# A change to a kernel

A Trainium2 kernel in Tile. Each change is traced through the code before it is run; then its result is given, and at the end why.

## The inputs

From the reference program:

~~~python
D_MODEL = 1024
BATCH = 1
SEQ = 256
DEPTH = 1
CHUNK = 64
Q_BLOCK = 128
EPS = 1e-6
NEG_INF = -1e30
N_ATTN_HEADS = 8
HEAD_DIM = D_MODEL // (2 * N_ATTN_HEADS)
V_HEAD_DIM = 2 * HEAD_DIM
QK_WIDTH = N_ATTN_HEADS * 2 * HEAD_DIM
ATTN_WIDTH = N_ATTN_HEADS * V_HEAD_DIM
D_RNN = (5 * D_MODEL) // 4
RNN_BLOCK = 64
N_RNN_BLOCKS = D_RNN // RNN_BLOCK
CONV_WIDTH = 4
RG_C = 8.0
N_BRANCH = 2
IN_SPLITS = (QK_WIDTH, 2 * QK_WIDTH, 2 * QK_WIDTH + ATTN_WIDTH,
             2 * QK_WIDTH + ATTN_WIDTH + D_RNN, 2 * QK_WIDTH + ATTN_WIDTH + 2 * D_RNN)
IN_COLS = 2 * QK_WIDTH + ATTN_WIDTH + 2 * D_RNN + N_BRANCH * D_MODEL
PEER_HEADS = 8
PEER_N_KEYS = 128
PEER_N_EXPERTS = PEER_N_KEYS ** 2
PEER_QDIM = 256
PEER_HALF = PEER_QDIM // 2
PEER_TOPK = 16
PEER_BLOCK = 128
N_HEADS = 8
HEAD_DIM_2 = 64
ATTN_WIDTH_2 = N_HEADS * HEAD_DIM_2
CONV_WIDTH_2 = D_MODEL // 2
CONV_KERNEL = 31
N_EXPERTS = 32
TOP_K = 4
D_EXPERT = D_MODEL
SWIGLU_LIMIT = 7.0
SWIGLU_ALPHA = 1.702
N_MOD = 6
def setup_inputs(seed=0):
    out = dict(first_inputs(seed))
    for name, value in second_inputs(seed + 1).items():
        if name != "x":
            out[name + "_2"] = value
    return out
def setup_inputs(seed=0):
    import zlib
    import numpy as np
    out = dict(_drawn_inputs(seed))
    spreads = {}
    factors = {'b_gate': 4.122,
     'q_norm_g': 2.845,
     'lambda_k2': 5.844,
     'b_rg_a': 7.416,
     'b_rg_x': 6.939,
     'b_ada_2': 2.706,
     'norm1_g_2': 7.014,
     'conv_b_2': 23.303,
     'conv_ln_g_2': 7.241,
     'conv_ln_b_2': 36.44,
     'b_router_2': 24.138,
     'b_exp_in_2': 27.671,
     'b_exp_out_2': 34.357,
     'norm2_g_2': 3.971}
    for name, (base, spread) in spreads.items():
        noise = np.random.default_rng([zlib.crc32(name.encode()), seed]).standard_normal(out[name].shape)
        drawn = base * np.exp(spread * noise) if base else spread * noise
        out[name] = jnp.asarray(drawn.astype(out[name].dtype))
    for name, factor in factors.items():
        out[name] = (out[name] * factor).astype(out[name].dtype)
    return out
~~~

## The kernel

This version passes the check below. Parts that the changes do not touch are left out, as marked.

~~~python
import heapq
import itertools
import math
from collections import deque
from contextlib import ExitStack
import concourse.bass as bass
import concourse.tile as tile
from concourse import mybir
from concourse._compat import with_exitstack
F32 = mybir.dt.float32
F32R = mybir.dt.float32r
U32 = mybir.dt.uint32
# ... lines 13 to 15 left out
OP = mybir.AluOpType
AX = mybir.AxisListType
PSUM = bass.MemoryType.PSUM
D = 1024
S = 256
NEG = -1e30
_COLS = [
# ... lines 23 to 33 left out
NCOLS = _n
MIX = (0.5, 1.5, 2, 2)
class Background:
# ... lines 37 to 40 left out
    def add(self, gen, delay=0.0):
        heapq.heappush(self.heap, (self.now + delay, self.n, gen))
        self.n += 1
    def step(self, us):
        self.now += us
        while self.heap and self.heap[0][0] <= self.now:
            _, n, gen = heapq.heappop(self.heap)
# ... lines 48 to 50 left out
    def drain(self):
        while self.heap:
            self.step(max(0.0, self.heap[0][0] - self.now))
# ... lines 54 to 63 left out
    def add(self, srcs, halves=2):
        self.todo.extend((s, halves) for s in srcs)
# ... lines 66 to 103 left out
def tile_kernel(ctx, tc, a, out, tap=None):
    nc = tc.nc
    tap = tap or (lambda name, t: None)
    ctx.enter_context(tc.manual_schedule())
    V, ACT, PE, GP = nc.vector, nc.scalar, nc.tensor, nc.gpsimd
    def pool(stack, name, bufs=1, space=None, side=None):
        kw = {}
        if space is not None:
            kw["space"] = space
        if side is not None:
            kw["side"] = side
        return stack.enter_context(tc.tile_pool(name=name, bufs=bufs, reuse_waits="tile", **kw))
    bg = Background()
    def products(ps, trios, start, stop):
        for n, (l, r) in enumerate(trios):
            PE.matmul(ps, l, r, start=start and n == 0, stop=stop and n == len(trios) - 1, skip_group_check=True)
        bg.step((0.107 if trios[0][1].shape[-1] <= 256 else 0.213) * len(trios))
    def by_channels(ps, w, act, start, stop, parts="hl"):
        (wh, wl), (ah, al) = w, act
        products(ps, [(wh, ah), (wh, al)] * ("h" in parts) + [(wl, ah)] * ("l" in parts), start, stop)
    def by_tokens(ps, act, w, start, stop, parts="hl"):
        (wh, wl), (ah, al) = w, act
        products(ps, [(ah, wh), (al, wh)] * ("h" in parts) + [(ah, wl)] * ("l" in parts), start, stop)
    def mm(ps, lhsT, rhs, start=True, stop=True):
        PE.matmul(ps, lhsT, rhs, start=start, stop=stop, skip_group_check=True)
    def kslice(kt):
        return slice(kt // 2 * 256 + kt % 2, kt // 2 * 256 + 256, 2)
    const = pool(ctx, "const")
    cols = const.tile([128, NCOLS], F32, name="cols")
    nc.scalar.dma_start(out=cols, in_=a["cols"])
    def col(name, i=0, n=1):
        o, w = _OFF[name]
        return cols[:, o + i:o + i + n]
    X = const.tile([128, 2, D], F32, name="X")
    for tt in range(2):
        nc.sync.dma_start(out=X[:, tt], in_=a["x"][tt * 128:(tt + 1) * 128])
    iota = const.tile([128, 128], F32, name="iota")
    GP.iota(iota, pattern=[[1, 128]], base=0, channel_multiplier=0, allow_small_or_imprecise_dtypes=True)
    diff = const.tile([128, 128], F32, name="diff")
    GP.iota(diff, pattern=[[1, 128]], base=0, channel_multiplier=-1, allow_small_or_imprecise_dtypes=True)
    ident = const.tile([128, 128], F32, name="ident")
    V.tensor_scalar(ident, diff, 0.0, None, op0=OP.is_equal)
    ones = const.tile([128, 128], F32, name="ones")
    V.memset(ones, 1.0)
    scr = const.tile([128, 2, 128], F32, name="scr")
    eps5 = const.tile([128, 1], F32, name="eps5")
# ... lines 150 to 155 stand in the diff
    stream.hip = pool(ws, "hi", 3)
    stream.lop = pool(ws, "lo", 2)
    w_in = a["w_in"]
    stream.add([w_in[cb, kh] for cb in range(15) for kh in range(2)])
    for nm, kt2 in (("w_br_attn", 4), ("w_br_rnn", 5), ("w_out", 4)):
        stream.add([a[nm][i] for i in range(kt2)])
    stream.add([a["w_peer_q"][cb, kh] for cb in range(4) for kh in range(2)])
    stream.add([a["peer_uT"][j] for j in range(64)])
    stream.add([a["peer_v"][j] for j in range(64)])
    for n in range(48):
        c = n // 16 * 2048 + n % 2 * 1024
        kt = n // 2 % 8
        stream.aside.append(a["w_ada_2"][kt * 128:(kt + 1) * 128, c:c + 1024])
# ... lines 169 to 173 left out
        stream.add([a[nm][i] for i in range(n2)])
    stream.load()
    def rsqrt(out, ms):
        GP.tensor_tensor(out=out, in0=ms, in1=nhalf.to_broadcast(list(ms.shape)), op=OP.pow)
    def power(pl, name, ms, n):
        r = pl.tile([128, n], F32, name=name)
        rsqrt(r, ms)
        return r
    def rms_rstd(src, pl, eps, junk):
        rs = []
        for tt in range(2):
            ss = pl.tile([128, 1], F32, name="ss")
            if tt:
                V.scalar_tensor_tensor(junk[1], src[:, 1], 1.0, src[:, 1], op0=OP.mult, op1=OP.mult, accum_out=ss)
            else:
                ACT.activation(junk[0], src[:, 0], AF.Square, accum_out=ss)
            V.tensor_scalar(ss, ss, 1.0 / D, eps, op0=OP.mult, op1=OP.add)
            rs.append(power(const, "rs%d" % tt, ss, 1))
            V.tensor_scalar(scr[:, tt], ident, rs[tt], None, op0=OP.mult)
        return rs
    def rotating(mem):
        n = {"ry": 0, "rj": 0}
        def tile(name):
            n[name] += 1
            o = 1024 * (name == "rj") + 512 * (n[name] % 2)
            return mem[:, o:o + 512]
        return tile
    def residual(banks, pl, eps, gain=None, scratch=None):
        scratch = scratch or (lambda n: pl.tile([128, 512], F32, name=n))
        rs = []
        ss = [pl.tile([128, 2], F32, name="ss2") for _ in range(2)]
        ys = list(banks)
        def mult(i):
            if gain is not None:
                ys[i] = scratch("ry")
                V.tensor_tensor(out=ys[i], in0=banks[i], in1=gain[:, i % 2 * 512:(i % 2 + 1) * 512], op=OP.mult)
        def add(i):
            x = X[:, i // 2, i % 2 * 512:(i % 2 + 1) * 512]
            V.tensor_tensor(out=x, in0=ys[i], in1=x, op=OP.add)
            ACT.activation(scratch("rj"), x, AF.Square, accum_out=ss[i // 2][:, i % 2:i % 2 + 1])
        def mean(tt):
            ms = pl.tile([128, 1], F32, name="ms")
            V.tensor_tensor(out=ms, in0=ss[tt][:, 0:1], in1=ss[tt][:, 1:2], op=OP.add)
            V.tensor_scalar(ms, ms, 1.0 / D, eps, op0=OP.mult, op1=OP.add)
            rs.append(power(const, "rs%d" % tt, ms, 1))
        def diag(tt):
            V.tensor_scalar(scr[:, tt], ident, rs[tt], None, op0=OP.mult)
        for f, n in ((mult, 0), (add, 0), (mult, 1), (add, 1), (mult, 2), (mean, 0), (add, 2), (mult, 3), (diag, 0),
                     (add, 3), (mean, 1), (diag, 1)):
            f(n)
        return rs
    def four_of(psS, psT, psO):
        s2 = psS.tile([128, 2, 512], F32, name="psS")
        return [s2[:, 0], s2[:, 1], psT.tile([128, 512], F32, name="psT"), psO.tile([128, 512], F32, name="psO")]
    def norm_T(src, tiles, put, rows=lambda kt: slice(kt * 128, (kt + 1) * 128)):
        ps = [p.tile([128, 512], F32, name=n) for p, n in tiles]
        for tt in range(2):
            for kt in range(8):
                mm(ps[kt % 4][:, kt // 4 * S + tt * 128:kt // 4 * S + (tt + 1) * 128], src[:, tt, rows(kt)], scr[:, tt],
                   kt < 4 and tt == 0, tt == 1)
            if tt == 0:
                stream.load()
                stream.ahead(1)
        for kt in range(8):
            put(kt, ps[kt % 4][:, kt // 4 * S:(kt // 4 + 1) * S])
            if kt == 1:
                stream.ahead(2, 2)
# ... lines 241 to 247 left out
    def wide_channels(banks, act, n):
        AH, AL = act
        for w, order in halves_of(n):
            for i, k, parts in order:
                hi, lo = w[k]
                for b in range(2):
                    c = slice((2 * i + b) * 128, (2 * i + b + 1) * 128)
                    by_channels(banks[i][:, b * S:(b + 1) * S], (hi[:, c], lo[:, c]), (AH[:, k], AL[:, k]),
                                k == 0 and b == 0, k == n - 1 and "l" in parts, parts)
    def tokens_product(banks, w, act, i, k, n, parts="hl"):
        tt, dh = divmod(i, 2)
# ... lines 259 to 269 stand in the diff
        stream.load()
        stream.ahead()
    def gated(ps, gate_):
        for i in range(4):
            m2 = gate_[:, 2 * i:2 * i + 2].rearrange("p b t -> p (b t)")
            V.tensor_tensor(out=m2, in0=ps[i], in1=m2, op=OP.mult)
            yield 1.2
    def mix(ps, gate_, other, mH, mL):
        n, m, H, L = [[t[:, 2 * i:2 * i + 2].rearrange("p b t -> p (b t)") for i in range(4)]
                      for t in (gate_, other, mH, mL)]
        def mult(i):
            V.tensor_tensor(out=n[i], in0=ps[i], in1=n[i], op=OP.mult)
            (GP if i else V).tensor_tensor(out=m[i], in0=m[i], in1=n[i], op=OP.add)
        def high(i):
            ACT.activation(H[i], m[i], AF.Copy)
# ... lines 285 to 302 left out
    def channels_half(ps, act, kg0, half, ktop):
        hi, lo = stream.next()
        AH, AL = act
        for b in range(4):
            for k in range(2):
                kg = kg0 + half * 2 + k
                c = slice(k * 512 + b * 128, k * 512 + (b + 1) * 128)
                by_channels(ps[b // 2][:, (b % 2) * S:(b % 2 + 1) * S], (hi[:, c], lo[:, c]), (AH[:, kg], AL[:, kg]),
                            kg == 0 and b % 2 == 0, kg == ktop)
    def tokens_half(ps, act, kg0, half, ktop):
        hi, lo = stream.next()
        AH, AL = act
        for k in range(2):
            kg = kg0 + half * 2 + k
            w = (hi[:, k * 512:(k + 1) * 512], lo[:, k * 512:(k + 1) * 512])
            for tt in range(2):
                t = slice(tt * 128, (tt + 1) * 128)
                by_tokens(ps[tt], (AH[:, kg, t], AL[:, kg, t]), w, kg == 0, kg == ktop)
    b1 = ExitStack()
    with b1:
        keep = pool(b1, "keep1")
        tmp = pool(b1, "tmp1", 2)
        small = pool(b1, "small1", 4)
        lin = pool(b1, "lin", 4, PSUM)
        psS = pool(b1, "psS", 1, PSUM)
        psT = pool(b1, "psT", 1, PSUM)
        psO = pool(b1, "psO", 1, PSUM)
        four = lambda: four_of(psS, psT, psO)
# ... lines 331 to 333 left out
        rs = rms_rstd(X, small, 1e-6, [qkv[:, 2, :D], qkv[:, 2, D:]])
# ... lines 335 to 348 left out
        GP.dma_start(out=lam, in_=a["lambdas"].partition_broadcast(128))
# ... lines 350 to 393 left out
        def qk_post(ps, which, hb4):
            qn, rr = [], []
            for tt in range(2):
                sq = tmp.tile([128, 512], F32, name="sq")
                ACT.activation(sq, ps[tt], AF.Square)
                ss = small.tile([128, 8], F32, name="qss")
                V.tensor_reduce(out=ss, in_=sq.rearrange("p (g d) -> p g d", d=64), axis=AX.X, op=OP.add)
                ms = small.tile([128, 8], F32, name="qms")
# ... lines 402 to 413 left out
            for tt in range(2):
# ... lines 415 to 417 left out
                ACT.activation(qT[which][:, hb4 * 4:(hb4 + 1) * 4, tt * 128:(tt + 1) * 128], pt, AF.Copy,
                               scale=col(("q_norm_g", "k_norm_g")[which]))
                yield 1.5
        def attention(h, tt):
# ... lines 422 to 433 left out
            for c in range(2):
                ACT.activation(e[:, c, :kl], ps[:, c, :kl], AF.Exp, scale=0.125, bias=m[:, c:c + 1],
                               accum_out=s[:, c:c + 1])
# ... lines 437 to 448 left out
            po = psO.tile([128, 512], F32, name="psO")
# ... lines 450 to 485 left out
            ps = [lin.tile([128, 512], F32, name="lin") for _ in range(2)]
# ... lines 487 to 496 left out
        sg = keep.tile([128, 16, S], F32, name="sg")
# ... lines 498 to 511 left out
                ps = psO.tile([128, 512], F32, name="psO")
# ... lines 513 to 519 left out
        def rnn_mid():
# ... lines 521 to 558 left out
            rHL.append((keep.tile([128, 10, S], F32R, name="Tt"), keep.tile([128, 10, S], F32R, name="At")))
# ... lines 560 to 567 left out
            ps = [lin.tile([128, 512], F32, name="lin") for _ in range(2)]
# ... lines 569 to 594 left out
        ps = [lin.tile([128, 512], F32, name="lin") for _ in range(4)]
        wide_channels(ps, rows[0], 8)
        bg.drain()
        tap("sg", sg)
        follow(gated(ps, sg[:, :8]))
        ps = four()
        wide_channels(ps, rHL[0], 10)
        mH = keep.tile([128, 8, S], F32R, name="hH")
        mL = keep.tile([128, 8, S], F32R, name="hL")
        follow(mix(ps, sg[:, 8:], sg[:, :8], mH, mL))
        ps = [lin.tile([128, 512], F32, name="lin") for _ in range(4)]
        wide_tokens(ps, (mH, mL), 8)
        rs = residual(ps, tmp, 1e-6, scratch=lambda n: tmp.tile([128, 512], F32, name="sq"))
    tap("xmid", X)
    b2 = ExitStack()
    with b2:
# ... lines 611 to 615 left out
        V.tensor_copy(out=iob, in_=iota[:, :, None].to_broadcast([128, 128, 4]))
# ... lines 617 to 621 left out
        lin = pool(us, "linu", 4, PSUM)
# ... lines 623 to 634 left out
        GP.dma_start(out=xd, in_=X)
        SK = qp.tile([128, 16, 128], F32, name="SK")
        GP.dma_start(out=SK, in_=a["sub_keysT"])
# ... lines 638 to 648 left out
        def routing(tt):
# ... lines 650 to 679 left out
            iF = rp.tile([128, 16, 16], F32, name="iF")
            V.tensor_copy(out=iF, in_=i16)
            pu = rp.tile([128, 2, 128], U32, name="pu")
# ... lines 683 to 698 left out
            for i in range(2):
                for hh in range(2):
                    r = slice(64 * hh, 64 * hh + 64)
                    eq = rp.tile([128, 64, 16], F32, name="eq")
# ... lines 703 to 721 left out
            ps = [lin.tile([128, 512], F32, name="lin") for _ in range(2)]
# ... lines 723 to 731 left out
            ps = lin.tile([128, 512], F32, name="lin")
# ... lines 733 to 757 left out
        def spread():
# ... lines 759 to 763 left out
            for t4 in range(S // 4):
# ... lines 765 to 777 left out
                if NA + j < 128:
                    ACT.activation(XB[:, j:, t], pj[:, NA + j:], AF.Copy)
# ... lines 780 to 791 left out
        ps = u_chunk()
        while scored[0] < 16:
            bg.step(0.5)
        qs.close()
        tap("sc", sc)
        xa = pool(b2, "xa")
        XA = xa.tile([128, NA, S], F32, name="XA")
# ... lines 799 to 802 left out
        bg.drain()
        tap("GT", GT)
# ... lines 805 to 808 left out
        gp_ = pool(gs, "gp", 2, side="right")
        slots.append([gp_.tile([128, 4, 128], F32, name=n, bufs=1) for n in ("Ag", "B")])
        def wsplit(j):
# ... lines 812 to 814 left out
            ACT.activation(wh, x_, AF.Copy)
# ... lines 816 to 818 left out
        bg.add(spread())
        for jp in range((128 - NA) // 2):
            ps = u_chunk()
            if 2 * jp + 2 == 128 - NA:
                bg.drain()
                gs.close()
                wp = pool(vs, "wp", 2)
                wx = {0: wsplit(0)}
            gelu(XB[:, 2 * jp:2 * jp + 2], ps)
        us.close()
        hbs.close()
        GP.dma_start(out=X, in_=xd)
        modp = pool(ctx, "modp", side="right")
        modr = modp.tile([128, 3, 512], F32, name="modr")
        GP.dma_start(out=modr, in_=a["b_ada_2"])
        mc = modp.tile([128, 4, 8], F32, name="mc")
        wr = modp.tile([128, 8, 32], F32, name="wr")
        g2p = modp.tile([128, 4, 2], F32, name="g2p")
        o2 = _OFF["norm2_g_2"][0]
# ... lines 838 to 845 stand in the diff
            i = 32 * ((v % 2) * 2 + half)
            return ident[:, i:i + 1], modr[:, v // 2]
        vp = pool(vs, "vp", 2, side="right")
        stream.wholep = pool(vs, "whole", 2)
        psV = pool(vs, "psV", 1, PSUM, side="right")
        acc = [[psV.tile([128, 512], F32, name="acc%d%d" % (tt, dh)) for dh in range(2)] for tt in range(2)]
        psC = pool(vs, "psC", 1, PSUM)
        psM = pool(vs, "psM", 1, PSUM)
        cs = vp.tile([128, 8], F32, name="cs", bufs=1)
        def silu_c():
            ACT.activation(cs, col("c_2", 0, 8), AF.Sigmoid)
            V.tensor_tensor(out=cs, in0=cs, in1=col("c_2", 0, 8), op=OP.mult)
            yield 0
        bg.add(silu_c(), 4)
        def mod_chunk(n):
            g, kt, h = n // 16, n // 2 % 8, n % 2
            acc_ = XA[:, 8 * g + 4 * h:8 * g + 4 * h + 4].rearrange("p j t -> p (j t)")
            raw, _ = stream.wholes.popleft()
# ... lines 864 to 867 left out
            if kt == 7 and h:
                bg.add(mod_rows(g), 2.5)
        def mod_rows(g):
            pm = psM.tile([128, 512], F32, name="psM")
            for q in range(4):
                part = XA[:, 8 * g + 2 * q:8 * g + 2 * q + 2].rearrange("p j t -> p (j t)")
                mm(pm[32 * q:32 * q + 32], ones[:, :32], part)
            yield 2.5
            V.tensor_tensor(out=modr[:, g], in0=pm, in1=modr[:, g], op=OP.add)
        def mod_columns():
            tap("modr", modr)
            pm_ = psC.tile([128, 3, 4, 4], F32, name="psC")
# ... lines 880 to 885 stand in the diff
            for j, gain in ((0, col("norm1_g_2", 0, 8)), (2, g2p.rearrange("p n j -> p (n j)"))):
                V.scalar_tensor_tensor(mc[:, j], mc[:, j], 1.0, gain, op0=OP.add, op1=OP.mult)
            yield 0
        def act(j, t):
            return [x_[:, t] for x_ in wx[j]]
        banks = [acc[tt][dh] for tt in range(2) for dh in range(2)]
        nmod = 0
        for w, order in halves_of(128):
            j = max(w)
            if j == 127:
                wx[127] = wsplit(127)
            else:
                wx = {j: wx[j], j + 1: wsplit(j + 1)}
            for i, k, parts in order:
                tokens_product(banks, w[k], act, i, k, 128, parts)
            if j >= 6:
                stream.load_aside()
            if stream.wholes and stream.age >= stream.wholes[0][1] + 3:
                mod_chunk(nmod)
                nmod += 1
                if nmod == 48:
                    bg.add(mod_columns(), 8)
        rs = residual(banks, vp, 1e-5, scratch=rotating(XA[:, 40:48].rearrange("p j t -> p (j t)")))
        vs.close()
    tap("x1", X)
    NE = 32
    C = 64
# ... lines 913 to 915 left out
    rings = [(pool(ctx, "ring1", RING1, side="right"), "w")] * RING1
# ... lines 917 to 927 left out
    def source(e, n, h, fixed):
        v, n = (w1v, n) if n < 4 else (w2v, n - 4)
        c = slice(0, 4 * D) if h is None else slice(2 * D * h, 2 * D * (h + 1))
        return v[e, n, :, c] if fixed else v[bass.ds(e, 1), n, :, c].rearrange("o p c -> p (o c)")
    def issue():
        p, n, h = chunks.popleft()
        if h is None:
            ring, name = rings[bigs[0] % (RING1 + RING2)]
            bigs[0] += 1
            w = ring.tile([128, 4 * D], F32, name=name)
        else:
            w = stream.rawp.tile([128, 2 * D], F32, name="raw")
# ... lines 940 to 944 left out
        issued.append((w, h))
# ... lines 946 to 949 left out
    def fetch(n):
        got = []
        while not got or got[-1][1] == 0:
            if not issued:
                issue()
            got.append(issued.popleft())
        w = 2 * D if n < 4 else D
        return [t[:, i:i + w] for t, _ in got for i in range(0, t.shape[-1], w)]
    def row(tiles, vec, dst):
        for half in range(2):
            i, r = mod_part(vec, half)
            p, name = tiles[half]
            pg = p.tile([128, 512], F32, name=name)
# ... lines 963 to 968 stand in the diff
        keep = pool(b3, "keep3")
        tmp = pool(b3, "tmp3", 2)
        small = pool(b3, "small3", 4)
        lin = pool(b3, "lin3", 4, PSUM)
        psS = pool(b3, "psS3", 1, PSUM)
        psT = pool(b3, "psT3", 1, PSUM)
        psO = pool(b3, "psO3", 1, PSUM)
        four = lambda: four_of(psS, psT, psO)
        hH = keep.tile([128, 8, S], F32R, name="hH")
        hL = keep.tile([128, 8, S], F32R, name="hL")
        sg = keep.tile([128, 16, S], F32, name="sg")
        def put3(kt, ps):
            ACT.activation(hH[:, kt], ps, AF.Identity, scale=mc[:, 0, kt:kt + 1], bias=mc[:, 1, kt:kt + 1])
            y = sg[:, kt % 4]
            V.tensor_scalar(y, ps, mc[:, 0, kt:kt + 1], mc[:, 1, kt:kt + 1], op0=OP.mult, op1=OP.add)
            (GP if kt > 1 else V).tensor_tensor(out=hL[:, kt], in0=y, in1=hH[:, kt].bitcast(F32), op=OP.subtract)
        norm_T(X, [(psT, "psT"), (psO, "psO"), (lin, "lin"), (lin, "lin")], put3)
        qk = keep.tile([128, 2, 4, S], F32, name="qk")
# ... lines 987 to 992 left out
        rowg = vt.rearrange("p a c -> p (a c)")
        z, e_, l_ = [sg[:, i] for i in range(3)]
        w_, F8 = sg[:, 12], sg[:, 13]
        nF8 = w_
        def setup2():
            V.memset(ap_[:, :, :30], 0.0)
            V.tensor_scalar(tri, diff, 0.0, NEG, op0=OP.is_gt, op1=OP.mult)
            yield 0
        bg.add(setup2(), 1)
        bf = sg[:, 8:10].rearrange("p a c -> p (a c)")
        GP.dma_start(out=bf, in_=a["b_exp_in_2"].rearrange("e (q c) -> (e q) c", q=4))
        def bias_parts():
            for j in range(3):
                bp = sg[:, 10 + j % 2].bitcast(BF16)
                ACT.activation(bp, bf, AF.Copy)
                yield 1
                if j < 2:
                    V.tensor_tensor(out=bf, in0=bf, in1=bp, op=OP.subtract)
# ... lines 1011 to 1016 stand in the diff
            ACT.activation(e_, e_, AF.Exp, scale=-1.0)
            yield 5
            V.tensor_scalar(w_, e_, 1.0, None, op0=OP.add)
            ACT.activation(l_, w_, AF.Ln)
            V.tensor_scalar(F8, w_, -1.0, None, op0=OP.add)
            V.tensor_tensor(out=e_, in0=e_, in1=F8, op=OP.subtract)
            ACT.activation(w_, l_, AF.Exp, scale=-1.0)
            yield 5
            V.tensor_tensor(out=e_, in0=e_, in1=w_, op=OP.mult)
            V.tensor_tensor(out=l_, in0=l_, in1=e_, op=OP.add)
            V.scalar_tensor_tensor(l_, z, 0.0, l_, op0=OP.min, op1=OP.subtract)
            yield 5
            one8 = sg[:, 3]
# ... lines 1030 to 1033 left out
        cw = col("conv_w_2", 0, 124).rearrange("p (b k) -> p b k", b=4)
        def tap_(dst, b, k):
            x_ = ap_[:, b, k:k + S]
            if k == 0:
                V.tensor_scalar(dst, x_, cw[:, b, 0:1], col("conv_b_2", b), op0=OP.mult, op1=OP.add)
            else:
                V.scalar_tensor_tensor(dst, x_, cw[:, b, k:k + 1], dst, op0=OP.mult, op1=OP.add)
        def convs():
# ... lines 1042 to 1045 left out
            part = sg[:, 8]
# ... lines 1047 to 1054 left out
        def conv_taps_pool(b):
            ACT.activation(cv[:, b], ap_[:, b, 0:S], AF.Identity, scale=cw[:, b, 0:1], bias=col("conv_b_2", b))
            for k in range(1, 31):
                p = sg[:, 14 + k % 2]
                ACT.activation(p, ap_[:, b, k:k + S], AF.Copy, scale=cw[:, b, k:k + 1])
                GP.tensor_tensor(out=cv[:, b], in0=cv[:, b], in1=p, op=OP.add)
# ... lines 1061 to 1064 left out
        def layer_norm():
            while waiting:
                yield 1
            pmu = psO.tile([128, 512], F32, name="psO")
            for b in range(4):
                mm(pmu[:, :S], ones, cv[:, b], b == 0, b == 3)
# ... lines 1071 to 1074 left out
            pv = psO.tile([128, 512], F32, name="psO")
# ... lines 1076 to 1094 left out
        def forget_attention(b, tt):
# ... lines 1096 to 1111 left out
            for hh in range(2):
                ACT.activation(e[:, hh, :kl], ps[:, hh, :kl], AF.Exp, scale=0.125, bias=m[:, hh:hh + 1],
                               accum_out=s[:, hh:hh + 1])
# ... lines 1115 to 1127 left out
            po = psO.tile([128, 512], F32, name="psO")
# ... lines 1129 to 1137 left out
        def heads():
            for b in range(4):
                for tt in range(2):
                    bg.add(forget_attention(b, tt))
                    yield 3.7
        for cb in range(9):
            ps = [lin.tile([128, 512], F32, name="lin") for _ in range(2)]
            for kh in range(2):
                for half in range(2):
                    (tokens_half if cb == 4 else channels_half)(ps, (hH, hL), kh * 4, half, 7)
            if cb < 2:
                b2_ = slice(2 * cb, 2 * cb + 2)
                val, gt = [p.rearrange("p (b t) -> p b t", b=2) for p in ps]
                sgt = sg[:, 4 + 2 * cb:6 + 2 * cb]
                ACT.activation(sgt, gt, AF.Sigmoid)
                V.tensor_tensor(out=ap_[:, b2_, 30:], in0=val, in1=sgt, op=OP.mult)
            for i in range(2):
                p = ps[i]
                pb = p.rearrange("p (b t) -> p b t", b=2)
                if cb in (2, 3):
                    ACT.activation(qk[:, cb - 2, 2 * i:2 * i + 2], pb, AF.Copy)
                elif cb == 4:
                    ACT.activation(vt[:, i], p, AF.Copy)
                elif cb > 4:
                    ACT.activation(sg[:, (cb - 5) * 4 + 2 * i:(cb - 5) * 4 + 2 * i + 2], pb, AF.Copy)
            if cb == 0:
                bg.add(convs(), 1.5)
            if cb == 1:
                bg.add(conv_taps_pool(3), 1.5)
                bg.add(layer_norm(), 40)
                pf_ = lin.tile([128, 512], F32, name="lin")
                hi, lo = stream.next()
                for kt in range(8):
                    c = slice(kt * 128, (kt + 1) * 128)
                    by_channels(pf_[:, :S], (hi[:, c], lo[:, c]), (hH[:, kt], hL[:, kt]), kt == 0, kt == 7)
                bg.add(forget_gates(pf_), 1)
            if cb == 4:
                bg.add(heads(), 1.5)
            if cb in (2, 4, 6, 8):
                issue()
        def gates():
            for i in range(2, 6):
                i %= 4
                ACT.activation(sg[:, 4 * i:4 * i + 4], sg[:, 4 * i:4 * i + 4], AF.Sigmoid)
                yield 1.5
        while heads_left:
            bg.step(0.5)
        bg.add(gates(), 4)
        bg.add(row([(psT, "psT")] * 2, "g1", rowg), 0)
        ps = [lin.tile([128, 512], F32, name="lin") for _ in range(4)]
        wide_channels(ps, (aH, aL), 4)
        bg.drain()
        follow(gated(ps, sg[:, 8:]))
        ps = four()
        wide_channels(ps, cHL[0], 4)
        mH = keep.tile([128, 8, S], F32R, name="hH")
# ... lines 1194 to 1201 stand in the diff
    keep = pool(ctx, "keep4")
    small = pool(ctx, "small4", 2)
    work = pool(ctx, "work4", 2)
    ps1 = pool(ctx, "ps1", 1, PSUM)
    psy = pool(ctx, "psy", 1, PSUM)
    psh = pool(ctx, "psh", 1, PSUM)
    psx = pool(ctx, "psx", 2, PSUM)
    psc = pool(ctx, "psc", 2, PSUM)
# ... lines 1210 to 1216 stand in the diff
    gx = keep.tile([128, 2, NX], F32, name="gx")
    nx = keep.tile([1, 1], I32, name="nx")
    ex = keep.tile([1, NX], I32, name="ex")
    b1p = keep.tile([96, 2 * D], BF16, name="b1p")
    GP.dma_start(out=b1p, in_=b1d.rearrange("j (e q) c -> (j e) (q c)", q=4))
    oh1 = keep.tile([96, NE], BF16, name="oh1")
    ohp = keep.tile([96, NE], BF16, name="ohp")
    perm = keep.tile([128, 6, NE], F32, name="perm")
    idt = keep.tile([1, NE], I32, name="idt")
    ohx = keep.tile([96, NX], BF16, name="ohx")
    pmod = keep.tile([128, 1], F32, name="pmod")
    fg = keep.tile([128, D], F32, name="fg")
    b2t = fg[:NE]
    GTt = keep.tile([NE, S], F32, name="GTt")
    rowg = keep.tile([128, D], F32, name="rowg")
    def one_hots(pos, first=lambda tt: None):
        P = work.tile([128, 2, 2, C], F32, name="P")
        for tt in range(2):
            first(tt)
            for e in range(2):
                V.tensor_scalar(P[:, tt, e], iota[:, 1:C + 1], pos(tt, e), rs[tt],
                                op0=OP.is_equal, op1=OP.mult)
        return P, work.tile([128, 8, 2, C], F32, name="xe")
    def dispatch(pair, half, parts=1):
        P, xe = pair
        n = 4 // parts
        for i in range(parts):
            px = psx.tile([128, n, 2 * C], F32, name="px")
            kts = range(4 * half + n * i, 4 * half + n * (i + 1))
            for k, kt in enumerate(kts):
                for tt in range(2):
                    mm(px[:, k], X[:, tt, kslice(kt)], P[:, tt].rearrange("p e c -> p (e c)"), k == 0 and tt == 0, tt == 1)
            for k, kt in enumerate(kts):
                ACT.activation(xe[:, kt].rearrange("p e c -> p (e c)"), px[:, k], AF.Identity,
                               scale=mc[:, 2, kt:kt + 1], bias=mc[:, 3, kt:kt + 1])
    def weights(pos, gates):
        Pg = work.tile([128, 2, 2, C], F32, name="Pg", bufs=1)
        for tt in range(2):
            for e in range(2):
                V.tensor_scalar(Pg[:, tt, e], iota[:, 1:C + 1], pos(tt, e), gates(tt, e),
                                op0=OP.is_equal, op1=OP.mult)
        return Pg
    def weights_T(Pg):
        pt = work.tile([128, 2, 128], F32, name="pt")
        pp = psx.tile([128, 2, 128], F32, name="px")
        for tt in range(2):
            PE.transpose(pp[:, tt], Pg[:, tt].rearrange("p e c -> p (e c)"), ident)
        V.tensor_copy(out=pt, in_=pp)
# ... lines 1265 to 1269 left out
    def product1(bank, parts, x, w, kt, first=True):
# ... lines 1271 to 1279 left out
    def gated_rows(pg, pu, cuts=1):
        n = pg.shape[-1]
        g, sgm = [work.tile([128, 512], F32, name=nm, bufs=1)[:, :n] for nm in ("g", "sgm")]
# ... lines 1283 to 1295 left out
    def stage1(xe, oh, fetch, before=None, x2=None, cuts=1):
        pg = ps1.tile([128, 512], F32, name="pg")
        pu = ps1.tile([128, 512], F32, name="pu")
        if x2:
            p2 = psy.tile([128, 512], F32, name="py").rearrange("p (a c) -> p a c", a=2)
        for kt in range(8):
# ... lines 1302 to 1320 left out
    def stage2(u, fetch, ys, par, p2=None, ys2=None, cuts=1):
# ... lines 1322 to 1328 left out
        if p2 is None:
            py = psy.tile([128, 512], F32, name="py")
        else:
            py = psx.tile([128, 512], F32, name="px")
            py2 = psx.tile([128, 256], F32, name="px")
# ... lines 1334 to 1343 left out
                ph = psc.tile([128, 2, 128], F32, name="pc")
                for j in range(2):
                    PE.transpose(ph[:, j], u[:, j:256:2], ident)
                hT2 = work.tile([128, 512], F32, name="sgm", bufs=1)[:, :256].rearrange("p (j t) -> p j t", j=2)
# ... lines 1348 to 1367 left out
    def more_slots():
        P = wr[:, 0:2]
        Pg = wr[:, 2:4]
        for tt in range(2):
# ... lines 1372 to 1375 left out
        px = psx.tile([128, 8, C2], F32, name="px")
        for kt in range(8):
            for tt in range(2):
                mm(px[:, kt], X[:, tt, kslice(kt)], P[:, tt], kt == 0 and tt == 0, tt == 1)
        for kt in range(8):
            V.tensor_scalar(xe2[:, kt], px[:, kt], mc[:, 2, kt:kt + 1], mc[:, 3, kt:kt + 1], op0=OP.mult, op1=OP.add)
        pp = psx.tile([128, 2, 128], F32, name="px")
        for tt in range(2):
            PE.transpose(pp[:C2, tt], Pg[:, tt], ident)
        V.tensor_copy(out=pt2, in_=pp[:C2])
    def combine(ys, pt, rows=128, first=False, more=None, then=None):
        for tt in range(2):
            for dh in range(2):
                pc = psc.tile([128, 512], F32, name="pc")
                c = slice(dh * 512, (dh + 1) * 512)
                if first:
                    mm(pc, GTt[:, tt * 128:(tt + 1) * 128], b2t[:, c], True, False)
                mm(pc, pt[:rows, tt], ys[:rows, c], not first, not more)
                if more:
                    mm(pc, more[1][:, tt], more[0][:, c], False, True)
                V.tensor_tensor(out=Y[:, tt, c], in0=pc, in1=(X if first else Y)[:, tt, c], op=OP.add)
# ... lines 1397 to 1401 left out
    def pair_of(q, first=lambda tt: None):
        return one_hots(columns(q, posm, perm[:, 0:2]), first)
    def pair_weights(q):
        return weights(columns(q, posm, perm[:, 0:2]), columns(q, gate, perm[:, 2:4]))
    def busiest():
        ps = psc.tile([128, 512], F32, name="pc")
        for tt in range(2):
            mm(ps[:, :NE], ones, sel[:, tt], tt == 0, tt == 1)
        V.tensor_copy(out=perm[:, 0:2], in_=posm)
        V.tensor_copy(out=perm[:, 2:4], in_=gate)
        V.tensor_copy(out=perm[:, 4], in_=ps[:, :NE])
        V.tensor_copy(out=perm[:, 5], in_=iota[:, :NE])
        v8 = small.tile([128, 8], F32, name="bv8")
        i8 = small.tile([128, 8], U32, name="bi8")
        V.max(out=v8, in_=perm[:, 4, :NE - 4])
        V.max_index(out=i8, in_max=v8, in_values=perm[:, 4, :NE - 4])
        b = small.tile([128, 1], F32, name="bF")
        V.tensor_copy(out=b, in_=i8[:, 0:1])
        hot, other = [small.tile([128, NE], F32, name=n) for n in ("bhot", "bother")]
        V.tensor_scalar(hot, iota[:, :NE], b, None, op0=OP.is_equal)
        V.tensor_scalar(other, hot, -1.0, 1.0, op0=OP.mult, op1=OP.add)
        V.memset(other[:, BUSY:BUSY + 1], 0.0)
        t = small.tile([128, 6, NE], F32, name="bt", bufs=1)
        to_busy, there = [small.tile([128, 6], F32, name=n) for n in ("btl", "bla")]
        V.tensor_tensor(out=t, in0=perm, in1=hot[:, None, :].to_broadcast([128, 6, NE]), op=OP.mult)
        V.tensor_reduce(out=to_busy, in_=t, axis=AX.X, op=OP.add)
        V.tensor_copy(out=there, in_=perm[:, :, BUSY])
        V.memset(hot[:, BUSY:BUSY + 1], 0.0)
        V.tensor_tensor(out=perm, in0=perm, in1=other[:, None, :].to_broadcast([128, 6, NE]), op=OP.mult)
        V.tensor_tensor(out=t, in0=hot[:, None, :].to_broadcast([128, 6, NE]),
                        in1=there[:, :, None].to_broadcast([128, 6, NE]), op=OP.mult)
        V.tensor_tensor(out=perm, in0=perm, in1=t, op=OP.add)
        V.tensor_copy(out=perm[:, :, BUSY], in_=to_busy)
        V.tensor_copy(out=idt, in_=perm[:1, 5])
        ids.append(idt)
        for j in range(3):
# ... lines 1438 to 1482 stand in the diff
            mm(ps[:, :NE], ones, sel[:, 0], True, False)
        mm(ps[:, :NE], utri, sel[:, tt], tt == 0, True)
        V.scalar_tensor_tensor(posm[:, tt], ps[:, :NE], 1.0, sel[:, tt], op0=OP.add, op1=OP.mult)
    pair = pair_of(0, positions)
    def gate_values():
        g4 = small.tile([128, 2, 4], F32, name="g4")
        gsum = small.tile([128, 2], F32, name="gsum")
        V.tensor_tensor(out=g4, in0=v8[:, :, :4], in1=v8[:, :, 0:1].to_broadcast([128, 2, 4]), op=OP.subtract)
        ACT.activation(g4, g4, AF.Exp)
        V.tensor_reduce(out=gsum, in_=g4, axis=AX.X, op=OP.add)
        V.reciprocal(gsum, gsum)
        V.tensor_tensor(out=g4, in0=g4, in1=gsum[:, :, None].to_broadcast([128, 2, 4]), op=OP.mult)
        for tt in range(2):
            V.tensor_tensor(out=eq[:, tt], in0=eq[:, tt], in1=g4[:, tt, :, None].to_broadcast([128, 4, NE]), op=OP.mult)
        V.tensor_reduce(out=gate, in_=eq.rearrange("p a k e -> p a e k"), axis=AX.X, op=OP.add)
        for j in range(3):
            r = slice(32 * j, 32 * j + 32)
            V.tensor_scalar(oh1[r], diff[r, r], 0.0, None, op0=OP.is_equal)
            V.tensor_scalar(pmod[r], diff[r, 32 * j:32 * j + 1], -1.0, None, op0=OP.mult)
    def extra_slots():
        cnt = small.tile([128, NE], F32, name="cnt")
        V.tensor_copy(out=cnt, in_=perm[:, 4])
        V.tensor_scalar(cnt[:, BUSY:BUSY + 1], cnt[:, BUSY:BUSY + 1], -float(C2), None, op0=OP.add)
        more = small.tile([128, 4, NE], F32, name="more")
        for j in range(3):
            V.tensor_scalar(more[:, j], cnt, float(C * (j + 1)), None, op0=OP.is_gt)
        V.tensor_tensor(out=more[:, 3], in0=more[:, 0], in1=more[:, 1], op=OP.add)
        V.tensor_tensor(out=more[:, 3], in0=more[:, 3], in1=more[:, 2], op=OP.add)
        cin = small.tile([128, NE], F32, name="cin")
        V.tensor_tensor_scan(out=cin, data0=ones[:, :NE], data1=more[:, 3], initial=0.0, op0=OP.mult, op1=OP.add)
        V.tensor_copy(out=nx, in_=cin[:1, NE - 1:NE])
        V.tensor_tensor(out=more[:, 3], in0=cin, in1=more[:, 3], op=OP.subtract)
        big = work.tile([128, 2, NX, NE], F32, name="ys", bufs=1)
        V.tensor_tensor(out=big[:, 0], in0=cin[:, None, :].to_broadcast([128, NX, NE]),
                        in1=iota[:, :NX, None].to_broadcast([128, NX, NE]), op=OP.is_le)
        es, eid = [small.tile([128, NX], F32, name=n) for n in ("es", "eid")]
        V.tensor_reduce(out=es, in_=big[:, 0], axis=AX.X, op=OP.add)
        V.tensor_tensor(out=big[:, 0], in0=es[:, :, None].to_broadcast([128, NX, NE]),
                        in1=iota[:, None, :NE].to_broadcast([128, NX, NE]), op=OP.is_equal)
        V.tensor_tensor(out=big[:, 1], in0=big[:, 0], in1=perm[:, None, 5].to_broadcast([128, NX, NE]), op=OP.mult)
        V.tensor_reduce(out=eid, in_=big[:, 1], axis=AX.X, op=OP.add)
        for j in range(3):
            r = slice(32 * j, 32 * j + 32)
            V.tensor_scalar(ohx[r], eid[r], pmod[r], None, op0=OP.is_equal)
        V.tensor_copy(out=ex, in_=eid[:1])
        V.tensor_tensor(out=big[:, 1], in0=big[:, 0], in1=more[:, None, 3].to_broadcast([128, NX, NE]), op=OP.mult)
        base = small.tile([128, NX], F32, name="base")
        V.tensor_reduce(out=base, in_=big[:, 1], axis=AX.X, op=OP.add)
        V.tensor_tensor(out=base, in0=base, in1=iota[:, :NX], op=OP.subtract)
        V.tensor_scalar(base, base, float(C), -float(C), op0=OP.mult, op1=OP.add)
        V.tensor_scalar(es, es, float(BUSY), -float(C2), op0=OP.is_equal, op1=OP.mult)
        V.tensor_tensor(out=base, in0=base, in1=es, op=OP.add)
        for tt in range(2):
# ... lines 1536 to 1570 left out
            ps = psc.tile([128, 512], F32, name="pc")
# ... lines 1572 to 1602 left out
    def final(tt, dh):
        c = slice(dh * 512, (dh + 1) * 512)
        (V if dh else GP).tensor_tensor(out=O[:, tt, c], in0=Y[:, tt, c], in1=fg[:, c], op=OP.mult)
        junk = work.tile([128, 512], F32, name="g", bufs=1)
        ACT.activation(junk, Y[:, tt, c], AF.Square, accum_out=fss[:, tt, dh:dh + 1])
        if tt and dh:
            ms, r = fss[:, :, 2], fss[:, :, 3]
# ... lines 1610 to 1620 left out
        V.tensor_copy(out=pcol, in_=posx[:, :, bass.ds(i, 1)].rearrange("p a o -> p (a o)"))
        gcol = work.tile([128, 2], F32, name="gcol")
        V.tensor_copy(out=gcol, in_=gx[:, :, bass.ds(i, 1)].rearrange("p a o -> p (a o)"))
        oh = work.tile([96, 1], BF16, name="xoh")
        V.tensor_copy(out=oh, in_=ohx[:, bass.ds(i, 1)])
# ... lines 1626 to 1633 left out
        for half in range(2):
# ... lines 1635 to 1641 left out
def _layout(inputs):
# ... lines 1643 to 1648 left out
    parts = {
# ... lines 1650 to 1656 left out
    cols = ca(np.concatenate([parts[k] if k in parts else colv(i[k]) for k, _ in _COLS], axis=1))
# ... lines 1658 to 1698 left out
~~~

## The check

Each version is built for the chip and then run in the instruction-level simulator with its race detector on. The run must end, and the outputs must be finite and agree with the reference within bounds. A version can fail by a data race, a semaphore race, a deadlock, NaN or inf, wrong values, a read of memory that it has not written, or a refusal by the build. The simulator fills memory that was never written with NaN and refuses most reads of bytes that still belong to an earlier tile. Tile gives a tile its slot at its first write; tiles of one tag take their slots in the order in which the code first writes them, while other ready work may be reordered; a deadlock over slots is found when the kernel is built.

## Change 1, to the kernel above

~~~diff
--- before.py
+++ after.py
@@ -150,6 +150,7 @@
     V.memset(eps5, 1e-5)
     nhalf = const.tile([128, 1], F32, name="nhalf")
     V.memset(nhalf, -0.5)
+    const.tile([128, 8], F32, name="pad")
     ws = ExitStack()
     stream = Stream(nc)
     stream.rawp = pool(ctx, "raw", 3)
@@ -259,11 +260,13 @@
         c = slice(dh * 512, (dh + 1) * 512)
         by_tokens(banks[i], act(k, slice(tt * 128, (tt + 1) * 128)), (w[0][:, c], w[1][:, c]), k == 0,
                   k == n - 1 and "l" in parts, parts)
-    def wide_tokens(banks, act, n):
+    def wide_tokens(banks, act, n, done=lambda i: None):
         AH, AL = act
         for w, order in halves_of(n):
             for i, k, parts in order:
                 tokens_product(banks, w[k], lambda k, t: (AH[:, k, t], AL[:, k, t]), i, k, n, parts)
+                if k == n - 1 and "l" in parts:
+                    done(i)
     def follow(gen):
         bg.add(gen)
         bg.step(0)
@@ -838,8 +841,8 @@
         with nc.allow_non_contiguous_dma(reason="a column's order"):
             for h in range(2):
                 for j in range(2):
-                    nc.scalar.dma_start(out=g2p[64 * h:64 * h + 64, :, j], in_=a["cols"][j::2, o2 + h:o2 + 8:2])
-                    nc.scalar.dma_start(out=wr[64 * h:64 * h + 64, j::2], in_=a["w_router_2"][j::2, h::2])
+                    GP.dma_start(out=g2p[64 * h:64 * h + 64, :, j], in_=a["cols"][j::2, o2 + h:o2 + 8:2])
+                    GP.dma_start(out=wr[64 * h:64 * h + 64, j::2], in_=a["w_router_2"][j::2, h::2])
         VEC = {"sh1": 0, "sc1": 1, "g1": 2, "sh2": 3, "sc2": 4, "g2": 5}
         def mod_part(name, half):
             v = VEC[name]
@@ -880,6 +883,7 @@
             for g in range(3):
                 for k in range(4):
                     mm(pm_[:, g, :, k], modr[:, g, kslice(k) if g else slice(k * 128, (k + 1) * 128)], ident[:, 0:128:32])
+                    yield 1
             for j, nm in enumerate(("sc1", "sh1", "sc2", "sh2")):
                 g, v = divmod(VEC[nm], 2)
                 V.tensor_copy(out=mc[:, j].rearrange("p (h k) -> p h k", h=2), in_=pm_[:, g, 2 * v:2 * v + 2])
@@ -963,6 +967,16 @@
             mm(pg, i.to_broadcast([128, 128]), r)
             ACT.activation(dst[:, half * 512:(half + 1) * 512], pg, AF.Copy)
             yield 2
+    NR = 32
+    route = pool(ctx, "route", side="right")
+    lg = route.tile([128, 2, NR], F32, name="lg")
+    crow = route.tile([128, NR], F32, name="crow")
+    v8 = route.tile([128, 2, 8], F32, name="v8")
+    i8 = route.tile([128, 2, 8], U32, name="i8")
+    iF = route.tile([128, 2, 8], F32, name="i8f")
+    eq = route.tile([128, 2, 4, NR], F32, name="eq4")
+    sel = route.tile([128, 2, NR], F32, name="sel")
+    utri = scr[:, 0]
     b1d = pool(ctx, "b1d", space=bass.MemoryType.DRAM).tile([3, 128, 512], BF16, name="b1d")
     b3 = ExitStack()
     with b3:
@@ -1011,6 +1025,18 @@
                     yield 1
                 GP.dma_start(out=b1d[j], in_=bp)
         bg.add(bias_parts(), 20)
+        def router_setup():
+            e = eq.rearrange("p a k e -> p (a k) e")
+            GP.tensor_tensor(out=e, in0=wr, in1=mc[:, 3, :, None].to_broadcast([128, 8, NR]), op=OP.mult)
+            yield 3
+            GP.tensor_tensor(out=wr, in0=wr, in1=mc[:, 2, :, None].to_broadcast([128, 8, NR]), op=OP.mult)
+            V.tensor_reduce(out=lg[:, 0], in_=e.rearrange("p k e -> p e k"), axis=AX.X, op=OP.add)
+            yield 2
+            pr = psO.tile([128, 512], F32, name="psO")
+            mm(pr[:, :NR], ones, lg[:, 0], True, False)
+            mm(pr[:, :NR], col("b_router_2")[:NR].to_broadcast([NR, 128]), ident[:NR, :NR], False, True)
+            ACT.activation(crow, pr[:, :NR], AF.Copy)
+        bg.add(router_setup(), 26)
         def forget_gates(pf_):
             V.tensor_scalar(z, pf_[:, :S], col("b_forget_2"), None, op0=OP.add)
             V.scalar_tensor_tensor(e_, z, -1.0, z, op0=OP.mult, op1=OP.max)
@@ -1194,8 +1220,59 @@
         mL = keep.tile([128, 8, S], F32R, name="hL")
         follow(mix(ps, sg[:, :8], sg[:, 8:], mH, mL))
         ps = [lin.tile([128, 512], F32, name="lin") for _ in range(4)]
-        wide_tokens(ps, (mH, mL), 8)
-        rs = residual(ps, tmp, 1e-5, gain=rowg, scratch=rotating(qk.rearrange("p a b t -> p (a b t)")))
+        scratch = rotating(qk.rearrange("p a b t -> p (a b t)"))
+        xT = sg[:, :8]
+        tb = four()
+        ss = [small.tile([128, 2], F32, name="ss2") for _ in range(2)]
+        rs = [None, None]
+        pl = []
+        def logits(tt, kts):
+            for kt in kts:
+                mm(pl[0][:, tt * NR:(tt + 1) * NR], xT[:, kt, tt * 128:(tt + 1) * 128], wr[:, kt], tt == 0 and kt == 0, kt == 7)
+        def mean(tt):
+            ms = small.tile([128, 1], F32, name="ms")
+            V.tensor_tensor(out=ms, in0=ss[tt][:, 0:1], in1=ss[tt][:, 1:2], op=OP.add)
+            V.tensor_scalar(ms, ms, 1.0 / D, 1e-5, op0=OP.mult, op1=OP.add)
+            rs[tt] = power(const, "rs%d" % tt, ms, 1)
+        def choose(tt):
+            V.scalar_tensor_tensor(lg[:, tt], pl[0][:, tt * NR:(tt + 1) * NR], rs[tt], crow, op0=OP.mult, op1=OP.add)
+            V.max(out=v8[:, tt], in_=lg[:, tt])
+            V.max_index(out=i8[:, tt], in_max=v8[:, tt], in_values=lg[:, tt])
+            V.tensor_copy(out=iF[:, tt], in_=i8[:, tt])
+            V.tensor_tensor(out=eq[:, tt], in0=iF[:, tt, :4, None].to_broadcast([128, 4, NR]),
+                            in1=iota[:, None, :NR].to_broadcast([128, 4, NR]), op=OP.is_equal)
+            V.tensor_reduce(out=sel[:, tt], in_=eq[:, tt].rearrange("p k e -> p e k"), axis=AX.X, op=OP.add)
+        def router_bank(i):
+            tt, half = divmod(i, 2)
+            c = slice(half * 512, half * 512 + 512)
+            t = slice(tt * 128, tt * 128 + 128)
+            x = X[:, tt, c]
+            y = scratch("ry")
+            V.tensor_tensor(out=y, in0=ps[i], in1=rowg[:, c], op=OP.mult)
+            V.tensor_tensor(out=x, in0=y, in1=x, op=OP.add)
+            yield (2.0, 2.4, 2.2, 2.2)[i]
+            for k in range(4):
+                PE.transpose(tb[i][:, k * 128:(k + 1) * 128], X[:, tt, kslice(4 * half + k)], ident)
+            xk = xT[:, 4 * half:4 * half + 4, t]
+            tk = tb[i].rearrange("p (k t) -> p k t", k=4)
+            if i == 3:
+                V.tensor_copy(out=xk[:, :2], in_=tk[:, :2])
+                ACT.activation(xk[:, 2:], tk[:, 2:], AF.Copy)
+            else:
+                ACT.activation(xk, tk, AF.Copy)
+            ACT.activation(scratch("rj"), x, AF.Square, accum_out=ss[tt][:, half:half + 1])
+            if half:
+                mean(tt)
+            if not pl:
+                pl.append(lin.tile([128, 512], F32, name="lin"))
+            yield (3.0, 1.3, 1.0, 1.0)[i]
+            logits(tt, range(4 * half, 4 * half + 4))
+            if half:
+                yield 0
+                choose(tt)
+        GP.tensor_scalar(utri, diff, 0.0, None, op0=OP.is_gt)
+        wide_tokens(ps, (mH, mL), 8, lambda i: bg.add(router_bank(i)))
+        bg.drain()
     tap("x3", X)
     ws.close()
     rings += [(pool(ctx, "ring2", RING2), "w")] * RING2
@@ -1210,7 +1287,6 @@
     while bigs[0] < RING1 + RING2:
         issue()
     Y = keep.tile([128, 2, D], F32, name="Y")
-    sel = keep.tile([128, 2, NE], F32, name="sel")
     gate = keep.tile([128, 2, NE], F32, name="gate")
     posm = keep.tile([128, 2, NE], F32, name="posm")
     posx = keep.tile([128, 2, NX], F32, name="posx")
@@ -1438,45 +1514,8 @@
             r = slice(32 * j, 32 * j + 32)
             V.tensor_scalar(ohp[r], perm[r, 5], pmod[r], None, op0=OP.is_equal)
     GP.dma_start(out=b2t, in_=a["b_exp_out_2"])
-    h2T = Y.rearrange("p a (k t) -> p (a k) t", t=S)
-    utri = work.tile([128, 512], F32, name="sgm", bufs=1)[:, :128]
-    ones4 = perm[:, 0]
-    for j in range(4):
-        r = slice(32 * j, 32 * j + 32)
-        GP.tensor_copy(out=ones4[r], in_=ident[r, r])
-    def put4(kt, ps):
-        sc_, sh_ = mc[:, 2, kt:kt + 1], mc[:, 3, kt:kt + 1]
-        if kt % 2:
-            V.tensor_scalar(h2T[:, kt], ps, sc_, sh_, op0=OP.mult, op1=OP.add)
-        else:
-            ACT.activation(h2T[:, kt], ps, AF.Identity, scale=sc_, bias=sh_)
-    norm_T(X, [(ps1, "pg"), (ps1, "pu"), (psx, "px"), (psx, "px")], put4, kslice)
-    tap("h2T", h2T)
-    V.tensor_scalar(utri, diff, 0.0, None, op0=OP.is_gt)
-    pr = psy.tile([128, 512], F32, name="py")
-    for kt in range(8):
-        r = slice(kt % 4 * 32, kt % 4 * 32 + 32)
-        mm(pr[r, :S], wr[:, kt], h2T[:, kt], kt < 4, kt > 3)
-    lgT = work.tile([128, 512], F32, name="g", bufs=1)[:, :S]
-    V.tensor_scalar(lgT, pr[:, :S], col("b_router_2"), None, op0=OP.add)
-    lg = psc.tile([128, 2, NE], F32, name="pc")
-    for tt in range(2):
-        mm(lg[:, tt], lgT[:, tt * 128:(tt + 1) * 128], ones4, tt == 0, tt == 1)
     for _ in row([(psc, "pc"), (psh, "ph")], "g2", rowg):
         pass
-    v8 = small.tile([128, 2, 8], F32, name="v8")
-    i8 = small.tile([128, 2, 8], U32, name="i8")
-    for tt in range(2):
-        V.max(out=v8[:, tt], in_=lg[:, tt])
-    for tt in range(2):
-        V.max_index(out=i8[:, tt], in_max=v8[:, tt], in_values=lg[:, tt])
-    iF = small.tile([128, 2, 8], F32, name="i8f")
-    V.tensor_copy(out=iF, in_=i8)
-    eq = small.tile([128, 2, 4, NE], F32, name="eq4")
-    for tt in range(2):
-        V.tensor_tensor(out=eq[:, tt], in0=iF[:, tt, :4, None].to_broadcast([128, 4, NE]),
-                        in1=iota[:, None, :NE].to_broadcast([128, 4, NE]), op=OP.is_equal)
-    V.tensor_reduce(out=sel, in_=eq.rearrange("p a k e -> p a e k"), axis=AX.X, op=OP.add)
     def positions(tt):
         ps = psc.tile([128, 512], F32, name="pc")
         if tt:
~~~

### Trace

1. The hunks, in order.
   - `pad` joins `const`.
   - `wide_tokens` gains `done(i)`, called after the last product of bank i.
   - `g2p` and `wr` load on `GP` instead of `nc.scalar`.
   - `mod_columns` yields 1 after each of 12 matmuls.
   - The pool `route` holds lg, crow, v8, i8, iF, eq and sel; utri becomes `scr[:, 0]`.
   - `router_setup` folds mc into wr and builds crow through a psO bank.
   - The b3 `residual` is replaced by four `router_bank` generators. They use ps (4 lin banks), tb (psS, psT, psO), a fifth lin tile `pl[0]`, xT in `sg[:, :8]`, and lg/sel.
   - `sel` leaves keep4, and the old routing after `b2t` goes.

2. `pad` is never written, so it has no reader either. The tiles in `route` take 256+128+64+64+64+1024+256 = 1856 bytes per partition, while the old `sel`, v8, i8, i8f and eq4 go away. Growth is small.

3. Is mc finished before b3 reads it? `mod_columns` is added with delay 8 and now needs 12 more units. `mod_chunk` starts near j = 6 and 48 chunks follow. Two chunks run per four j, so the last comes about j = 102. Each j costs 4 banks x 3 products x 0.213 = 2.56, so two dozen further j cover 20 units. The pm_ bank has no other printed writer. This closes on the count.

4. `router_setup`: is each operand legal and written? `GP` touches only wr, mc, eq and X-side SBUF, never PSUM. wr and mc are written in b2, and Tile orders the new DMA queue against the readers. e is [128, 8, 32], which eq holds exactly. `mm(pr, ones, lg[:, 0])` sums over partitions. The bias matmul has K = 32 with lhsT a broadcast [32,128] and rhs the 32x32 identity, giving b[n] in every row. Its first matmul starts and the second accumulates on the same columns. The psO tile is created, written and read without a yield between. The second use of eq, in `choose`, overwrites scratch whose readers are tracked. No fault appears here.

5. utri in `scr[:, 0]`: does someone still need the diagonal? The last printed reader is `norm_T(X, ..., put3)` at the start of b3, whose matmuls precede `GP.tensor_scalar(utri, ...)`. The removed `norm_T` was the later reader, and the b3 `residual` that refilled scr is removed with it. rs now enters through `choose` and `one_hots`. Closed.

6. Column layout: `kslice(4 * half + k)` for half 0 spans X columns 0 to 511 and for half 1 spans 512 to 1023, so each bank transposes only the x it has just updated. wr and mc[:, 2:4] use that kt order. xT reuses `sg[:, :8]`, the n of `mix`; those reads feed mH, which the products need before any `done`, and Tile orders the overwrite.

7. PSUM: lin 4 + psS 2 + psT 1 + psO 1 = 8 banks. `pl[0]` is the fifth lin tile. It takes the slot of ps[0], whose only reader, `y = ps[0] * rowg`, is emitted in the first stage of `router_bank(0)`. No wait cycle follows.

8. The accumulation in `pl[0]`: `start` is `tt == 0 and kt == 0`, so only the first matmul of bank 0's `logits` clears the bits. The Trainium skill's PSUM page states that such a matmul clears the bank's bits and overwrites its own output, and that others add or overwrite by the bits. Bank 0's logits (kt 0..3) must therefore come before bank 1's (kt 4..7), and both before `choose(0)`. Does the order in which the generators are resumed ensure that? Nothing in `router_bank` tests it; only the yields do.

9. The spacing of the `done` calls. The body of `halves_of` is left out. The loop over 128 shows its shape: `wx` keeps only j and j+1, and `if j == 127: wx[127] = wsplit(127)` is needed only if the group before had j = 125. So the last group is {126, 127}, and earlier groups hold one k. `lop` with 2 buffers agrees that no more than two lo halves live at once. For n = 8 the last group is then {6, 7}. If the bank is outermost, as is taken here, each bank has two calls of three products, each stepping 0.213 x 3 = 0.639, so the banks finish 1.278 apart.

10. Run by hand, with T the time at bank 0's `done`. The body of `step` after the pop is left out; it drops the due time, so requeueing at now plus the yield is taken.
   - Bank 0, stage 1: T+0.639, due T+2.639. The next step is T+3.195, where stage 2 (transposes, `pl` created) runs. Yield 3.0 makes stage 3 due T+6.195.
   - Bank 1: added T+1.278, stage 1 at T+1.917, yield 2.4, due T+4.317.
   - Bank 2: added T+2.556, stage 1 at T+3.195, due T+5.395.
   - Bank 3: added T+3.834, where the products end and `bg.drain()` begins. Stage 1 runs at once, due T+6.034.
   - Drain: bank 1 stage 2 at T+4.317, yield 1.3, stage 3 due T+5.617. Bank 2 stage 2 at T+5.395, stage 3 due T+6.395.
   - At T+5.617 bank 1 emits `logits(0, 4..7)`, then `yield 0`, then `choose(0)` in the same `while`. Bank 0's logits come only at T+6.195.

11. Does a finer split of the last group mend this? With "h" and "l" as separate calls (0.426 and 0.213), bank 0 stage 1 is at T+0.426 and stage 2 at T+2.556, so stage 3 is due T+5.556. Bank 1 stage 1 is at T+1.704, stage 2 at T+4.104, stage 3 at T+5.404. Bank 1 is still first. Bank 0 would come first only if the finishes lay further apart, about 1.9 as three k per bank would give.

12. Consequence of that order: kt 4..7 for tt = 0 go into `pl[0]` without a start, so they add onto whatever the old lin bank holds under set bits. `choose(0)` reads lg, v8, i8 and sel from that. Bank 0's matmuls come afterwards, and their start discards kt 4..7. Then, on the spacing taken, bank 2 (T+6.395) and bank 3 (stage 3 due T+7.034) fill the tt = 1 columns correctly, since the start at T+6.195 has cleared their bits. Tokens 0..127 are routed by finite but wrong logits. Tile orders every access as emitted, so there is no race, and the bank was written, so no unwritten read.

13. Weighing: the buffers, layouts, bank counts and the folded router algebra hold. The riskiest place is the order of `logits` in the shared accumulation bank, set only by `(2.0, 2.4, 2.2, 2.2)` and `(3.0, 1.3, 1.0, 1.0)`. On the spacing the printed lines imply, bank 1 overtakes bank 0 and the first half of the tokens would get wrong experts. The forecast is wrong values, with doubt left by the unprinted order in `halves_of` and the requeue in `step`.

Verdict before the run: it gives wrong values (chance of passing: 40 in 100).

### Result

The version read memory that it had not written, or went out of bounds.

~~~text
RuntimeError: Attempt to read data for psum tensor lin_14162 (id: 340) accessed memory that's potentially conflicting with
  - lin_14002 (line 1222, id: 333)
~~~

## Trying a fix

Steps 8, 10 and 12 hold this fault. `lin_14162` (340) is likely `pl[0]`; line 1222 creates `ps`, and 333 fits `ps[0]`, whose slot it takes. Bank 1's unstarted matmul reads those bytes under set bits. This repair orders `logits` by bank without relying on yields.

~~~diff
--- before.py
+++ after.py
@@ -1227,4 +1227,5 @@
         rs = [None, None]
         pl = []
+        summed = [0]
         def logits(tt, kts):
             for kt in kts:
@@ -1267,5 +1268,8 @@
                 pl.append(lin.tile([128, 512], F32, name="lin"))
             yield (3.0, 1.3, 1.0, 1.0)[i]
+            while summed[0] < i:
+                yield 0.25
             logits(tt, range(4 * half, 4 * half + 4))
+            summed[0] += 1
             if half:
                 yield 0
~~~

Bank 0's starting matmul now comes first whatever the spacing, and each later bank adds its logits in turn, so `choose` reads complete sums. The positive wait lets `bg.drain()` advance, bank 0 never waits, and no memory is added. The remaining risk is a hidden value fault: the unprinted layout of `b_router_2` was formerly summed over four partition groups, while `router_setup` takes only the first 32. A pass is more likely than not. Chance of passing: 73 in 100.

The patched version passed the check.

The run confirms that fixing the order of `logits` removes the refusal; it does not prove the recounted times, which rest on the left-out bodies of `halves_of` and `step`, and the patched version was not run on a chip. The patch cures the fault, whatever the yields. It gives up bank 1's early logits, which by the trace's times wait from T+5.617 to about T+6.367. The order among banks 1, 2 and 3 is more than the start needs, but by those times it holds neither 2 nor 3 back. The feared `b_router_2` fault did not show.

## Why change 1 failed

The rule comes from the check's statement: the simulator refuses most reads of bytes that still belong to an earlier tile. A matmul that accumulates under set bits reads them, so here the matmul with the start has to be the first one into the reused bank. Before the change, plain loops such as `mm(lg[:, tt], ..., tt == 0, tt == 1)` issued the start first, with no yield between.

A chip would be harmed (not run): the Trainium skill's PSUM page says a matmul without `first_mm` adds where the bit is set. `choose(0)` would route from stale sums, and bank 0's later start would discard kt 4..7.

The trace in hindsight. Steps 8 to 11 reached the order at fault, and the result agrees with them.

Step 12 went wrong at "the bank was written, so no unwritten read". It took bytes written under `ps[0]` as valid for `pl[0]`. Step 12 itself says the matmuls "add onto whatever the old lin bank holds", which describes the refused read, and step 7 had already noted that the fifth `lin` tile takes the slot of `ps[0]`. Together these give a refusal at the first matmul, before any wrong value reaches an output.

The wrong values of step 12 are what the PSUM page predicts for a chip, but step 13 ranked them first when the simulator stops earlier. The patched version passed, so the check found no second fault.

To carry over. When generators resumed by time share one PSUM accumulation tile, work out which resumption issues its first matmul. If that one lacks the start in a reused bank whose bits are still set, the simulator meets a read of the earlier tile before it meets wrong sums.
